# A change to a kernel

A Trainium2 kernel in raw Bass. Each change is traced through the code before it is run; then its result is given, and at the end why.

## The inputs

From the reference program:

~~~python
D_MODEL = 1024
BATCH = 1
SEQ = 512
DEPTH = 1
DEC_BATCH = 8
DEC_SEQ = 1
PAST_LEN = 256
PAGE_SIZE = 128
HEAD_DIM = 64
N_HEADS_A = 8
N_HEADS_B = 8
N_IDX_HEADS = 8
IDX_DIM = 64
TOPK_MAX = 256
D_FF = 4 * D_MODEL
Q_BLOCK = 128
FORGET_BIAS = 2.0
EPS = 1e-6
MASK_VALUE = -1e30
WIDTH_A = N_HEADS_A * HEAD_DIM
WIDTH_B = N_HEADS_B * HEAD_DIM
IN_SIZES = (WIDTH_A, WIDTH_A, WIDTH_A, WIDTH_B, WIDTH_B, WIDTH_B, N_IDX_HEADS * IDX_DIM, IDX_DIM, N_IDX_HEADS, N_HEADS_B, D_MODEL, D_MODEL)
D_IN = 3 * WIDTH_A + 3 * WIDTH_B + N_IDX_HEADS * IDX_DIM + IDX_DIM + N_IDX_HEADS + N_HEADS_B + 2 * D_MODEL
kernel_name = 'hybrid_dsa_fox_decode_step'
~~~

The reference program's inputs, by name, type and shape:

~~~text
x_prompt: float32 [1, 512, 1024]
x_sample: float32 [8, 1, 1024]
cache_k_a: float32 [1, 20, 128, 8, 64]
cache_v_a: float32 [1, 20, 128, 8, 64]
cache_k_idx: float32 [1, 20, 128, 64]
cache_k_b: float32 [1, 20, 128, 8, 64]
cache_v_b: float32 [1, 20, 128, 8, 64]
cache_logf_b: float32 [1, 20, 128, 8]
page_table: int32 [8, 2]
c_prompt: float32 [1, 1024]
c_sample: float32 [8, 1024]
w_ada: float32 [1, 1024, 6144]
b_ada: float32 [1, 6144]
g_norm1: float32 [1, 1024]
w_in: float32 [1, 1024, 5712]
b_forget: float32 [1, 8]
g_qa: float32 [1, 64]
g_ka: float32 [1, 64]
g_qb: float32 [1, 64]
g_kb: float32 [1, 64]
w_o_a: float32 [1, 512, 1024]
w_o_b: float32 [1, 512, 1024]
w_out: float32 [1, 1024, 1024]
g_norm2: float32 [1, 1024]
w_up: float32 [1, 1024, 4096]
w_down: float32 [1, 4096, 1024]
~~~

## The kernel

This version passes the check below. Parts that the changes do not touch are left out, as marked.

~~~python
from contextlib import ExitStack
import numpy as np
import concourse.bass as bass
from concourse import mybir
ALU = mybir.AluOpType
ACT = mybir.ActivationFunctionType
F32 = mybir.dt.float32
F32R = mybir.dt.float32r
I32 = mybir.dt.int32
AX_X = mybir.AxisListType.X
P = 128
DM = 1024
SEQ = 512
NS = 8
T = SEQ + NS
HALF = T // 2
H = 8
HD = 64
NCH = DM // P
QB = SEQ // P
PAGE = 128
NPAGE = 2
PAST = PAGE * NPAGE
L = PAST + 1
# ... lines 25 to 32 left out
QA, KA, VA, QBC, KBC, VBC, QI, KI, WI, FL, GA, GB = np.cumsum(
    [0, 512, 512, 512, 512, 512, 512, 512, 64, 8, 8, 1024]).tolist()
# ... lines 35 to 47 stand in the diff
        (4, 8), (4, 9), (4, 10), (4, 11),
        (8, 0), (8, 1), (8, 2)]
KEYS_AT = [2, 2, 3, 2, 3, 2, 2]
# ... lines 51 to 60 stand in the diff
            return tile
        n -= count
def landed_value(i):
    return 16 * sum(dma_count(j) for j in range(i % RAW, i + 1, RAW))
def par(i):
    return 0 if i < T_GATE + 4 else i % 2
def act_evac_value(i, half):
    return 2 * i + half + 1
def layer(nc, a):
    ctx = ExitStack()
    with ctx:
        def sem(name):
            return ctx.enter_context(nc.semaphore(name))
        place = {"at": nc.sbuf_base + 32}
        place["at"] -= place["at"] % 32
        def sb(name, shape, dt=F32, at=None):
            size = int(np.prod(shape[1:])) * 4
            size += -size % 32
            if at is None:
                at = place["at"]
                place["at"] += size
            return nc.alloc_sbuf_tensor_at(name, list(shape), dt, offset=at), at, at + size
        def new(name, shape, dt=F32):
            return sb(name, shape, dt)[0]
        ident = new("ident", [P, P])
        ones = new("ones", [P, P])
        dist = new("dist", [P, SEQ])
        cmask = new("cmask", [P, P])
# ... lines 89 to 95 stand in the diff
        bforget = new("bforget", [P, 1])
# ... lines 97 to 106 left out
        w_hi = new("w_hi", [P, SPL, NCH, P], F32R)
        w_lo = new("w_lo", [P, SPL, NCH, P], F32R)
# ... lines 109 to 145 left out
        assert place["at"] <= nc.sbuf_usable_end, (place["at"], nc.sbuf_usable_end)
# ... lines 147 to 149 left out
        isr, _, iss_at = sb("isr", [P, NS, NPAGE, H], F32, o_at + 4 * T * 4)
# ... lines 151 to 156 stand in the diff
        gate, _, rows_at = sb("gate", [P, 2 * NCH, T], F32, base)
        kv1, _, at = sb("kv1", [P, NPAGE, SEQ], F32, lg_at)
        prod0, _, at = sb("prod0", [P, NPAGE, SEQ], F32, at)
        prod1, _, at = sb("prod1", [P, NPAGE, SEQ], F32, at)
        ptz, _, at = sb("ptz", [P, 2 * NPAGE, 9 * NS * H], F32, at)
        qbc1, _, at = sb("qbc1", [P, SEQ], F32, at)
        lgs, _, at = sb("lgs", [P, 2, NPAGE, NS * H], F32, at)
        assert at <= pt_at + 4 * 4096, (at, pt_at)
        rows_l, _, at = sb("rows_l", [64, 2, L], F32, rows_at)
        rows_f, _, at = sb("rows_f", [64, L], F32, at)
        pself, _, at = sb("pself", [64, 2, H], F32, at)
        qbc0, _, at = sb("qbc0", [P, SEQ], F32, at)
# ... lines 169 to 171 left out
        om, _, at = sb("om", [64, 2, SEQ], F32, kv0_at)
        mix, _, at2 = sb("mix", [P, 2, 3, HALF], F32, at)
        u_hi, _, at2 = sb("u_hi", [P, 16, T], F32R, o_at)
        u_lo, _, at2 = sb("u_lo", [P, 16, T], F32R, at2)
        u_f, _, at2 = sb("u_f", [P, 4, HALF], F32, at2)
        xs8, _, at2 = sb("xs8", [P, 2, NS], F32, at2)
        y_tok, _, at2 = sb("y_tok", [P, QB, DM], F32, at2)
        y_stok, _, at2 = sb("y_stok", [NS, DM], F32, at2)
        assert at2 <= nc.sbuf_usable_end, (at2, nc.sbuf_usable_end)
        x_tok, _, e1 = sb("x_tok", [P, QB, DM], F32, base)
        x_stok, _, e1 = sb("x_stok", [NS, DM], F32, e1)
        cond, _, e1 = sb("cond", [9, DM], F32, e1)
        vec_rows, _, e1 = sb("vec_rows", [64, P], F32, e1)
        sig, _, e1 = sb("sig", [P, NCH * 9], F32, e1)
        nbuf, _, e1 = sb("nbuf", [P, 4, T], F32, e1)
# ... lines 187 to 192 stand in the diff
        zsm, _, e2 = sb("zsm", [P, T], F32, base)
        assert e2 <= base + 4096
        lf, _, e2 = sb("lf", [P, 4, T], F32, fd_at)
        assert e2 <= fd_at + 5 * 4 * SEQ
        bank = [ctx.enter_context(nc.psum_tensor(f"bank{i}", [P, SEQ], F32)) for i in range(8)]
# ... lines 198 to 202 left out
        ada_landed = [sem("ada_landed0"), sem("ada_landed1")]
        raw_landed = [sem(f"raw_landed{i}") for i in range(RAW)]
# ... lines 205 to 209 left out
        cond_ready = sem("cond_ready")
# ... lines 211 to 213 left out
        sq_ready = sem("sq_ready")
# ... lines 215 to 220 stand in the diff
        mod_ready = sem("mod_ready")
# ... lines 222 to 224 left out
        hi_ready = sem("hi_ready")
        lo_ready = sem("lo_ready")
        proj_done = sem("proj_done")
        act_evac = sem("act_evac")
        xs_ready = sem("xs_ready")
        dve_evac = sem("dve_evac")
# ... lines 231 to 275 left out
        kv_landed = [sem("kv_landed0"), sem("kv_landed1")]
# ... lines 277 to 308 left out
        ada_v = a["w_ada"][0].rearrange("(k p) n -> p k n", p=P)
        def tile_dmas(i):
            dst = raw[:, i % RAW]
            if i == T_SMALL:
                return [(dst[:, :, 0:HD], w_in_v[:, :, KI:KI + HD]), (dst[:, :, 64:64 + H], w_in_v[:, :, WI:WI + H]),
# ... lines 314 to 327 stand in the diff
                m = i - T_OUT
                return [(dst, wout_v[:, :, m * P:(m + 1) * P])]
            return [(dst, w_in_v[:, :, col:col + P])]
# ... lines 331 to 344 left out
        def _(sp):
# ... lines 346 to 361 left out
            sp.dma_start(x_tok[:, :, :], a["x_prompt"][0].rearrange("(t p) n -> p t n", p=P)).then_inc(x_landed, 16)
# ... lines 363 to 372 stand in the diff
                if i >= RAW:
                    sp.wait_ge(lo_ready, i - RAW + 1)
                for dst, src in tile_dmas(i):
                    sp.dma_start(dst, src).then_inc(raw_landed[i % RAW], 16)
            for i in range(RAW):
# ... lines 378 to 391 left out
            for i in range(NS * NPAGE):
# ... lines 393 to 395 left out
                sp.dma_start(lfp[:, i % 2, H * (i // 2):H * (i // 2) + H],
                             a["cache_logf_b"][0, bass.ds(pages[i], 1)].rearrange("o p d -> p (o d)")).then_inc(lfp_landed, 16)
            def sample_stores(m):
# ... lines 399 to 402 left out
                for j, name in ((1, ["k_b_s", "k_a_s"][m]), (2, ["v_b_s", "v_a_s"][m])):
# ... lines 404 to 410 stand in the diff
                    for hh in range(2):
                        sp.dma_start(fbc[:, p % 2, hh, :], negf_d[2 * c + hh].partition_broadcast(P)).then_inc(fbc_landed[p % 2], 16)
                load(first + 1 + RAW)
                load(first + 2 + RAW)
                sp.wait_ge(tok_ready, p + 1)
                dst = a[["k_b_p", "k_a_p"][m]][0, 0].rearrange("(t p) h d -> p t (h d)", p=P)
                sp.dma_start(dst[:, :, c * P:(c + 1) * P], tok[:, 1, :].rearrange("p (t c) -> p t c", t=QB)).then_inc(k_stored, 16)
                load(first + 3 + RAW)
                sp.wait_ge(v_ready, p + 1)
                dst = a[["v_b_p", "v_a_p"][m]][0, 0].rearrange("(t p) h d -> p t (h d)", p=P)
                sp.dma_start(dst[:, :, c * P:(c + 1) * P], v_tok[:, p % 2]).then_inc(v_stored, 16)
# ... lines 422 to 424 left out
                if p == 2:
# ... lines 426 to 431 stand in the diff
                m, b = unit // NS, unit % NS
                for pg in range(NPAGE):
                    sp.dma_start(dst[:, pg, :], a[which + "ba"[m]][0, bass.ds(pages[b * NPAGE + pg], 1)].rearrange("o p h d -> p (o h d)"))\
# ... lines 435 to 440 left out
            def load_values(v):
                if v < 2:
                    sp.wait_ge([prod_dve, prod_pool][v], NS)
                elif v < 4:
                    sp.wait_ge(prod_used, 2 * NS - 3 + v)
                else:
                    sp.wait_ge(pv_used, v - 3)
# ... lines 448 to 459 stand in the diff
                    if i == unit_tile(n - 2, keys_at):
# ... lines 461 to 494 left out
            def link(ins):
                steps[0] += 1
                ins.then_inc(pool_self, 1)
                pool.wait_ge(pool_self, steps[0])
# ... lines 499 to 569 left out
        def _(pe):
            mm, tr = nc.tensor.matmul, nc.tensor.transpose
# ... lines 572 to 585 left out
            def norm_sums(n):
                pe.wait_ge(consts, 2)
                for j in range(NCH):
                    pe.wait_ge(sq_ready, NCH * n + j + 1)
                    mm(bank[4][:, 0:HALF], ones[:, :], nrm[:, j % 2, 0:HALF], start=j == 0, stop=j == NCH - 1)
# ... lines 591 to 623 stand in the diff
                    x_h, x_l = src[0][:, k0 + k, n0:n0 + HALF], src[1][:, k0 + k, n0:n0 + HALF]
                    mm(out, w_hi[:, i % SPL, k, :], x_h, start=first and k == ks[0], stop=False)
                    mm(out, w_hi[:, i % SPL, k, :], x_l, start=False, stop=False)
                    end = mm(out, w_lo[:, i % SPL, k, :], x_h, start=False, stop=last and k == ks[-1])
                return end
            def project(i, half):
                if half == 0:
# ... lines 631 to 640 stand in the diff
                    pe.wait_ge(lg_ready, U - 1)
                if U % 8 == 0:
                    pe.wait_ge(back_read, 2 * p + 2)
                mm(bank[4 + U % 2][:, 0:width(qb)], q_pad[:, p % 2, hh, qb * P:(qb + 1) * P],
# ... lines 645 to 653 left out
            def values(p, hh):
# ... lines 655 to 658 left out
                for kb in range(QB):
                    last = mm(bank[7][64 * hh:64 * hh + 64, kb * P:SEQ], v_tok[:, p % 2, kb, 64 * hh:64 * hh + 64],
# ... lines 661 to 667 stand in the diff
                    else:
                        pe.wait_ge(v_ready, p)
                        before = sum(at[0] < p for at in SIDE)
                        if before:
                            pe.wait_ge(side_read, before)
                else:
                    pe.wait_ge(tok_read, 2 * p + kd)
# ... lines 675 to 692 left out
            def side_step(e):
                p, bk = SIDE[e][0], bank[2 + e % 2]
# ... lines 695 to 720 left out
            for i in range(T_PAIR):
                project(i, 0)
                project(i, 1)
                if i == 2:
                    pe.wait_ge(sm_ready, 3)
                    for t in range(QB):
# ... lines 727 to 733 stand in the diff
                    if p == 0:
                        if s == 0:
                            pe.wait_ge(act_evac, act_evac_value(T_PAIR - 1, 1))
# ... lines 737 to 750 left out
                    if p < N_PAIRS:
# ... lines 752 to 755 left out
                            to_features(p, 0)
# ... lines 757 to 762 stand in the diff
                pe.wait_ge(dist_ready, 1)
                mm(bank[6][0:64, 0:L], spread[:, :], srow[:, :], start=True, stop=True).then_inc(dist_spread, 1)
# ... lines 765 to 815 left out
            sample_outputs(1)
# ... lines 817 to 823 stand in the diff
                    if i >= T_WO + 2:
                        pe.wait_ge(dve_evac, 2 * (i - 2 - T_WO) + half + 1)
# ... lines 826 to 840 stand in the diff
            for q in range(2):
                with pe.Fori(0, 4) as it:
                    for b in range(4):
                        i = T_MLP + 32 * q + b
# ... lines 845 to 851 stand in the diff
                with pe.Fori(0, 4) as it:
                    for b in range(4):
                        i = T_MLP + 32 * q + 16 + b
                        kg, mb = b % 2, b // 2
                        pe.wait_ge(hi_ready, it * 4 + (i + 1))
                        pe.wait_ge(lo_ready, it * 4 + (i + 1))
                        for half in range(2):
                            if kg == 0:
                                pe.wait_ge(dve_evac, it * 4 + (32 + 16 * q + 2 * (mb - 2) + half + 1))
                            half_tile(i, half, bank[2 + half + 4 * mb][:, 0:HALF], src=(u_hi, u_lo), k0=8 * kg,
                                      first=kg == 0, last=kg == 1).then_inc(proj_done, 1)
# ... lines 863 to 871 left out
        def _(act):
            A = nc.scalar.activation
            steps = [0]
            def link(ins):
                steps[0] += 1
                ins.then_inc(act_self, 1)
                act.wait_ge(act_self, steps[0])
# ... lines 879 to 881 left out
            for j in range(0, NCH, 2):
                act.wait_ge(xt_done, j + 1)
                A(x_t[:, j, 0:SEQ], bank[j % 4][:, :], ACT.Copy).then_inc(xt_act, 1)
            def norm_act(n):
# ... lines 886 to 888 left out
                    A(nrm[:, j % 2, :], x_t[:, j, :], ACT.Square).then_inc(sq_ready, 1)
# ... lines 890 to 907 stand in the diff
                    A(h_hi[:, j, 0:SEQ], nrm[:, j % 2, 0:SEQ], ACT.Copy).then_inc(h_hi_ready, 1)
                act.wait_ge(nf_ready, (NCH + 1) * (n + 1))
                A(h_hi[:, :, SEQ:T], nsm[:, 0], ACT.Copy).then_inc(h_hi_ready, 1)
            round_h(0)
            def round_w(i):
                act.wait_ge(raw_landed[i % RAW], landed_value(i))
                if i >= SPL:
                    act.wait_ge(proj_done, 2 * (i - SPL + 1))
# ... lines 916 to 924 stand in the diff
                        act.wait_ge(tok_done, 3 * (p - 1) + kd + 1)
                    A(z[:, kd, 0:HALF], bank[0][:, 0:HALF], ACT.Copy).then_inc(act_evac, 1)
# ... lines 927 to 936 stand in the diff
                w = width(U % 4)
# ... lines 938 to 940 left out
            def store_pt(U):
# ... lines 942 to 945 left out
                A(p_t[:, hh, 0:qb + 1, qb * P:(qb + 1) * P], bank[6][:, 0:width(qb)].rearrange("p (k c) -> p k c", k=qb + 1),
                  ACT.Copy).then_inc(pt_ready, 1)
# ... lines 948 to 964 left out
            def store_v(p):
# ... lines 966 to 968 left out
                A(v_tok[:, p % 2], bank[2][:, :].rearrange("p (t c) -> p t c", t=QB), ACT.Copy).then_inc(v_ready, 1)
            def round_o(p):
                act.wait_ge(pv_done, 2 * p + 2)
                A(o_hi[:, p, 0:SEQ], bank[7][:, :], ACT.Copy).then_inc(o_hi_ready, 1)
            def relu_scores(n):
# ... lines 974 to 976 left out
                    act.wait_ge(idx_sum, n - 1)
# ... lines 978 to 983 stand in the diff
                if e < 4:
                    ins = A(ki_pt[:, 4 * e:4 * e + 4, :], bk[:, :].rearrange("p (a c) -> p a c", a=4), ACT.Copy)
                elif e == 4:
                    ins = A(isr[:, :, :, :].rearrange("p b g h -> p (b g h)"), bk[:, 0:P], ACT.Relu)
                elif e == 5:
# ... lines 989 to 994 left out
            for i in range(T_PAIR):
                for half in range(2):
# ... lines 997 to 1008 left out
                    last.then_inc(act_evac, 1)
                round_w(i + 2)
                if i == 1:
                    act.wait_ge(sm_ready, 1)
                    rows = slice(ROW_FL, ROW_FL + H)
                    link(A(lf[rows, 2, :], lf[rows, 1, :], ACT.Exp, scale=-1.0))
                    A(lf[rows, 3, :], lf[rows, 2, :], ACT.Ln, bias=1.0).then_inc(lf_step, 1)
                if i == 3:
                    act.wait_ge(smt_done, 1)
# ... lines 1018 to 1032 stand in the diff
                    else:
# ... lines 1034 to 1039 left out
                    if p < N_PAIRS:
# ... lines 1041 to 1044 left out
                            store_back(p, 0)
# ... lines 1046 to 1051 stand in the diff
            def row_exps():
# ... lines 1053 to 1056 left out
            def store_pts():
                act.wait_ge(pts_turned, 1)
                act.wait_ge(s_consts, 3)
                A(ptz[:, :, :].rearrange("p g (b x) -> p g b x", b=NS)[:, :, :, 0:H],
                  bank[6][:, 0:256].rearrange("p (g b h) -> p g b h", g=2 * NPAGE, b=NS), ACT.Copy).then_inc(pts_ready, 1)
                A(s8[:, 6:8, :].rearrange("p a h -> p (a h)"), bank[7][0:NS, 0:16], ACT.Copy).then_inc(pts_ready, 1)
            for i in range(T_GATE + 3, T_WO):
                if i == T_GATE + 11:
                    row_exps()
# ... lines 1066 to 1072 stand in the diff
                    act.wait_ge(act_evac, act_evac_value(T_WO - 1, 1))
# ... lines 1074 to 1080 stand in the diff
                    act.wait_ge(mf_ready, 2 * m + half + 1)
# ... lines 1082 to 1090 stand in the diff
                act.wait_ge(raw_landed[i % RAW], it * 16 + landed_value(i))
                act.wait_ge(proj_done, it * 8 + 2 * (i - SPL + 1))
                A(w_hi[:, i % SPL], raw[:, i % RAW], ACT.Copy).then_inc(hi_ready, 1)
            def up_tile(q, b, it):
                n = 32 * q + 2 * b
                for half in range(2):
                    act.wait_ge(proj_done, it * 8 + (2 * (T_MLP + 32 * q + b) + half + 1))
                    if q or b >= 2:
                        act.wait_ge(u_lo_ready, it * 8 + (n + half - 3))
                    A(u_f[:, 2 * (b % 2) + half, :], bank[half + 4 * ((T_MLP + b) % 2)][:, 0:HALF], ACT.Relu).then_inc(act_evac, 1)
# ... lines 1101 to 1131 left out
        def _(dve):
            steps = [0]
            def link(ins):
                steps[0] += 1
                ins.then_inc(dve_self, 1)
                dve.wait_ge(dve_self, steps[0])
# ... lines 1138 to 1145 left out
            def norm_root(n):
                dve.wait_ge(sq_used, NCH * (n + 1))
                dve.tensor_scalar(nbuf[:, 0, 0:HALF], bank[4][:, 0:HALF], 1.0 / DM, EPS, ALU.mult, ALU.add)
                dve.tensor_scalar(nbuf[:, 0, HALF:T], bank[5][:, 0:HALF], 1.0 / DM, EPS, ALU.mult, ALU.add).then_inc(ms_ready, 1)
                dve.wait_ge(rs_ready, n + 1)
                link(dve.tensor_tensor(nbuf[:, 2, :], nbuf[:, 0, :], nbuf[:, 1, :], ALU.mult))
                link(dve.tensor_tensor(nbuf[:, 2, :], nbuf[:, 2, :], nbuf[:, 1, :], ALU.mult))
# ... lines 1153 to 1170 stand in the diff
                def rest(j):
                    dve.wait_ge(h_hi_ready, (NCH + 1) * n + j + 1)
                    dve.tensor_tensor(h_lo[:, j, 0:SEQ], nrm[:, j % 2, 0:SEQ], h_hi[:, j, 0:SEQ].bitcast(F32),
                                      ALU.subtract).then_inc(h_lo_ready, 1)
                for j in range(NCH):
# ... lines 1176 to 1178 left out
                    dve.tensor_scalar(nrm[:, j % 2, 0:SEQ], nrm[:, j % 2, 0:SEQ], amul[:, j, 0:1],
                                      mod_t[:, shift + j, 0:1], ALU.mult, ALU.add).then_inc(nf_ready, 1)
# ... lines 1181 to 1190 left out
            def rest_w(i):
                dve.wait_ge(hi_ready, i + 1)
                dve.tensor_tensor(w_lo[:, i % SPL], raw[:, i % RAW], w_hi[:, i % SPL].bitcast(F32), ALU.subtract).then_inc(lo_ready, 1)
# ... lines 1194 to 1326 left out
            rows = slice(ROW_FL, ROW_FL + H)
# ... lines 1328 to 1338 left out
            dve.scalar_tensor_tensor(out=zsm[rows, :], in0=lf[rows, 0, :], scalar=0.0, in1=lf[rows, 3, :],
                                     op0=ALU.min, op1=ALU.subtract).then_inc(sm_ready, 2)
            dve.wait_ge(sm_ready, 3)
            link(dve.tensor_scalar(lf[rows, 0, :], zsm[rows, :], -1.0, None, ALU.mult))
            dve.tensor_tensor_scan(lf[rows, 1, 0:SEQ], ones[rows, 0:1].to_broadcast([H, SEQ]), lf[rows, 0, 0:SEQ], 0.0,
                                   ALU.mult, ALU.add).then_inc(negf_ready, 1)
            rest_w(4)
# ... lines 1346 to 1348 left out
            dve.wait_ge(sm_ready, 4)
# ... lines 1350 to 1356 stand in the diff
                        index_sum(2 * s + 1)
# ... lines 1358 to 1370 left out
                    if s in (2, 4, 6):
                        rest_w(first + 1 + s // 2)
                    if p < N_PAIRS:
                        if s in (2, 4):
# ... lines 1375 to 1380 stand in the diff
                        SAMPLE_STEPS[p, s]()
# ... lines 1382 to 1433 left out
            for i in range(T_GATE + 3, T_WO):
# ... lines 1435 to 1444 left out
                rest_w(i + 2)
            for m in range(2):
                own_features(m)
# ... lines 1448 to 1454 stand in the diff
                for half in range(2):
                    cols = slice(half * HALF, (half + 1) * HALF)
                    b = half + 4 * par(i)
                    dve.wait_ge(proj_done, 2 * i + half + 1)
                    dve.tensor_tensor(mix[:, half, 0, :], bank[b + 2][:, 0:HALF], gate[:, 2 * m, cols], ALU.mult)
                    dve.tensor_tensor(mix[:, half, 1, :], bank[b][:, 0:HALF], gate[:, 2 * m + 1, cols], ALU.mult).then_inc(dve_evac, 1)
                    dve.wait_ge(dve_evac, 2 * m + half + 1)
                    dve.tensor_tensor(mix[:, half, 2, :], mix[:, half, 0, :], mix[:, half, 1, :], ALU.add).then_inc(mf_ready, 1)
# ... lines 1463 to 1466 left out
            def add_gated(bk, half, m, vec, done):
# ... lines 1468 to 1470 left out
                if half:
                    dve.wait_ge(dve_evac, done * 2 + (2 * NCH + 1))
                    dve.tensor_tensor(xs8[:, 0:1, :], bk[:, n:HALF].unsqueeze(1), g[:, :, 1:9], ALU.mult).then_inc(xs_ready, 1)
                last = dve.scalar_tensor_tensor(out=xs, in0=bk[:, 0:n].unsqueeze(1), scalar=g[:, 0, 0:1], in1=xs,
                                                op0=ALU.mult, op1=ALU.add)
                if half:
# ... lines 1477 to 1482 stand in the diff
                for half in range(2):
                    dve.wait_ge(proj_done, 2 * i + half + 1)
                    add_gated(bank[half + 4 * par(i)], half, slice(m, m + 1), slice(16 + m, 17 + m), m)
            norm_root(1)
            norm_apply(1)
            def rest_loop(i, it):
                dve.wait_ge(hi_ready, it * 4 + (i + 1))
                dve.tensor_tensor(w_lo[:, i % SPL], raw[:, i % RAW], w_hi[:, i % SPL].bitcast(F32), ALU.subtract).then_inc(lo_ready, 1)
            for q in range(2):
                with dve.Fori(0, 4) as it:
                    for b in range(4):
# ... lines 1494 to 1500 stand in the diff
                            slot = 2 * (b % 2) + half
                            cols = slice(half * HALF, (half + 1) * HALF)
                            dve.wait_ge(u_hi_ready, it * 8 + (n + half + 1))
                            dve.tensor_tensor(u_lo[:, bass.ds(it * 4 + b, 1), cols], u_f[:, slot:slot + 1, :],
                                              u_hi[:, bass.ds(it * 4 + b, 1), cols].bitcast(F32), ALU.subtract).then_inc(u_lo_ready, 1)
# ... lines 1506 to 1532 left out
    for name, value in inputs.items():
# ... lines 1534 to 1541 left out
~~~

## The check

Each version is built for the chip and then run in the instruction-level simulator with its race detector on. The run must end, and the outputs must be finite and agree with the reference within bounds. A version can fail by a data race, a semaphore race, a deadlock, NaN or inf, wrong values, a read of memory that it has not written, or a refusal by the build. The simulator fills memory that was never written with NaN and refuses most reads of bytes that still belong to an earlier tile. The race detector takes semaphore waits and drains, with what follows from them, as order. Queue order serves between TensorE's matmuls and transposes, except in the row-tile case below; on another engine it does not order a compute instruction's write after an earlier compute instruction's read, whatever the distance. It also counts as data races, when nothing orders them, two engines on one PSUM bank and 32-partition quadrant, reads included; two matmuls from different row tiles of one tiling mode into one bank and quadrant; and two Pool instructions in which different Q7 cores both read or both write the same 16 partitions, the cores being counted from each operand's start partition. A wait on an engine's compute instruction covers its earlier compute instructions. Most reads of SBUF or PSUM bytes last written under another tensor's name are refused, padding included.

## Change 1, to the kernel above

~~~diff
--- before.py
+++ after.py
@@ -35,13 +35,16 @@
 N_PAIRS = 8
 T_SMALL, T_QI = 0, 1
 T_PAIR = T_QI + 4
-T_GATE = T_PAIR + 3 * N_PAIRS
+ADA_FROM = 5
+ADA_TILES = 6
+T_GATE = T_PAIR + 3 * N_PAIRS + ADA_TILES * (N_PAIRS - ADA_FROM + 1)
 T_WO = T_GATE + 2 * NCH
-T_OUT = T_WO + NCH
+T_ADA = T_WO + NCH
+T_OUT = T_ADA + NCH
 T_MLP = T_OUT + NCH
 RAW = 4
 SPL = 2
-ADA_BLOCKS = 12
+ADA_BLOCKS = 4
 ROW_FL = 96
 SIDE = [(2, 8), (2, 9), (2, 10), (2, 11),
         (3, 8), (3, 11),
@@ -51,10 +54,19 @@
 VALUES_AT = {13: 6, 14: 6, 15: 4}
 def pair_mixer(p):
     return p // 4, p % 4
+def first_tile(p):
+    return T_PAIR + 3 * p + ADA_TILES * max(0, p - ADA_FROM)
+def ada_tile(i):
+    if T_ADA <= i < T_OUT:
+        return ADA_TILES * (N_PAIRS + 1 - ADA_FROM) + i - T_ADA
+    for p in range(ADA_FROM, N_PAIRS + 1):
+        if first_tile(p) + 3 <= i < first_tile(p) + 3 + ADA_TILES:
+            return ADA_TILES * (p - ADA_FROM) + i - first_tile(p) - 3
+    return None
 def dma_count(i):
     if i == T_SMALL:
         return 3
-    return 2 if T_WO <= i < T_OUT else 1
+    return 2 if T_WO <= i < T_ADA else 1
 def unit_tile(n, slots):
     for tile, count in slots:
         if n < count:
@@ -89,7 +101,7 @@
         vec_t = new("vec_t", [P, 64])
         mod_t = new("mod_t", [P, 48, 9])
         amul = new("amul", [P, NCH, 9])
-        cond_t = new("cond_t", [P, NCH, 9])
+        cond_h = new("cond_h", [P, NCH, 18], F32R)
         g_col = new("g_col", [P, 2])
         gq = new("gq", [P, 2])
         gk_row = new("gk_row", [P, 2, HD])
@@ -151,6 +163,7 @@
         iss = sb("iss", [P, NS, NPAGE], F32, iss_at)[0]
         ts_a, _, kv0_at = sb("ts_a", [NS, 3, SEQ], F32, fbc_at)
         kv0, _, dist_at = sb("kv0", [P, NPAGE, SEQ], F32, kv0_at)
+        mod_row2 = sb("mod_row2", [18, 2, 2 * P], F32, kv0_at + 4 * SEQ)[0]
         sqs = sb("sqs", [NS, SEQ], F32, kv0_at)[0]
         dist_s, _, at = sb("dist_s", [NS, L], F32, dist_at)
         assert at <= lg_at
@@ -187,6 +200,7 @@
         nrm, _, e1 = sb("nrm", [P, 2, T], F32, e1)
         nsm, _, e1 = sb("nsm", [P, 2, NCH, NS], F32, e1)
         mod_row, _, e1 = sb("mod_row", [9, 2, SEQ], F32, e1)
+        cond_t, _, e1 = sb("cond_t", [P, NCH, 9], F32, e1)
         ada, _, e1 = sb("ada", [P, 2, NCH, SEQ], F32, o_at)
         assert e1 <= nc.sbuf_usable_end
         del e1
@@ -215,6 +229,8 @@
         sq_used = sem("sq_used")
         ms_ready = sem("ms_ready")
         rs_ready = sem("rs_ready")
+        cond_hi = sem("cond_hi")
+        cond_lo = sem("cond_lo")
         mod_done = sem("mod_done")
         mod_row_ready = sem("mod_row_ready")
         mod_turned = sem("mod_turned")
@@ -314,14 +330,17 @@
                         (dst[:, :, ROW_FL:ROW_FL + H], w_in_v[:, :, FL:FL + H])]
             if i < T_PAIR:
                 col = QI + (i - T_QI) * P
-            elif i < T_GATE:
-                p, kd = (i - T_PAIR) // 3, (i - T_PAIR) % 3
+            elif ada_tile(i) is not None:
+                col = ADA_BLOCKS * SEQ + ada_tile(i) * P
+                return [(dst, ada_v[:, :, col:col + P])]
+            elif i < first_tile(N_PAIRS):
+                p = max(p for p in range(N_PAIRS) if first_tile(p) <= i)
                 m, c = pair_mixer(p)
-                col = [[QBC, KBC, VBC], [QA, KA, VA]][m][kd] + c * P
+                col = [[QBC, KBC, VBC], [QA, KA, VA]][m][i - first_tile(p)] + c * P
             elif i < T_WO:
-                m, g = (i - T_GATE) // 2, (i - T_GATE) % 2
-                col = [GA, GB][g] + m * P
-            elif i < T_OUT:
+                j = i - (T_GATE if i >= T_GATE + 3 else first_tile(N_PAIRS))
+                col = [GA, GB][j % 2] + j // 2 * P
+            elif i < T_ADA:
                 m = i - T_WO
                 return [(dst[:, 0:4], wob_v[:, :, m * P:(m + 1) * P]), (dst[:, 4:8], woa_v[:, :, m * P:(m + 1) * P])]
             else:
@@ -363,10 +382,9 @@
             sp.dma_start(x_stok[:, :], a["x_sample"][:, 0, :]).then_inc(x_landed, 16)
             for b in range(2):
                 sp.dma_start(ada[:, b], ada_v[:, :, b * SEQ:(b + 1) * SEQ]).then_inc(ada_landed[b], 16)
-            with sp.Fori(1, ADA_BLOCKS // 2) as it:
-                for b in range(2):
-                    sp.wait_ge(mod_done, it * 2 + (b - 1))
-                    sp.dma_start(ada[:, b], ada_v[:, :, bass.ds((it * 2 + b) * SEQ, SEQ)]).then_inc(ada_landed[b], 16)
+            for b in range(2, ADA_BLOCKS):
+                sp.wait_ge(mod_done, b - 1)
+                sp.dma_start(ada[:, b % 2], ada_v[:, :, b * SEQ:(b + 1) * SEQ]).then_inc(ada_landed[b % 2], 16)
             def load(i):
                 if i == T_SMALL:
                     sp.wait_ge(zeroed, 1)
@@ -404,7 +422,7 @@
                     sp.dma_start(a[name][0, :, 0].rearrange("b h d -> b (h d)"), ts[:, j, :]).then_inc(stored, 16)
             for p in range(N_PAIRS):
                 m, c = pair_mixer(p)
-                first = T_PAIR + 3 * p
+                first = first_tile(p)
                 if m == 0:
                     if p >= 2:
                         sp.wait_ge(lg_ready, 8 * (p - 1))
@@ -426,6 +444,9 @@
                     sp.wait_ge(wi_stored, 16)
                     sp.dma_start(wbc[:, :, :], wi_d.rearrange("b h -> (b h)").partition_broadcast(P).rearrange("p (b h) -> p b h", h=H))\
                         .then_inc(wbc_landed, 16)
+                if p >= ADA_FROM:
+                    for i in range(first + 4 + RAW, first_tile(p + 1) + 1 + RAW):
+                        load(i)
                 if p == 6:
                     sample_stores(0)
             def load_pages(dst, which, unit, landed):
@@ -448,12 +469,13 @@
                 load_pages(vbuf[v % 4], "cache_v_", v, val_landed[v % 4])
             keys_at = [(T_GATE + 8 + j, count) for j, count in enumerate(KEYS_AT)]
             values_at = [(T_GATE + 5 + j, count) for j, count in VALUES_AT.items()]
-            for i in range(T_PAIR + 3 * N_PAIRS + RAW + 1, T_MLP):
+            for i in range(first_tile(N_PAIRS) + RAW + 1, T_MLP):
                 load(i)
                 if i == T_GATE + 8:
                     sample_stores(1)
                     sp.wait_ge(q_stored, 32)
                     sp.wait_ge(o_lo_ready, N_PAIRS)
+                    sp.wait_ge(mod_turned, ADA_BLOCKS + 12)
                     load_keys(0)
                     load_keys(1)
                 for n in range(2, 2 * NS):
@@ -591,33 +613,25 @@
                     mm(bank[5][:, 0:HALF], ones[:, :], nrm[:, j % 2, HALF:T], start=j == 0, stop=j == NCH - 1)\
                         .then_inc(sq_used, 1)
             norm_sums(0)
-            def ada_products(b, value, rows=None, room=None):
-                pe.wait_ge(ada_landed[b], value)
-                for k in range(NCH):
-                    if k == NCH - 1 and rows is not None:
-                        pe.wait_ge(mod_row_ready, rows)
-                        pe.wait_ge(mod_ready, room)
-                    last = mm(bank[b][0:9, :], cond_t[:, k, :], ada[:, b, k, :], start=k == 0, stop=k == NCH - 1)
-                last.then_inc(mod_done, 1)
-            def ada_turn(b):
-                for q in range(4):
-                    last = tr(bank[2 + b][:, 9 * q:9 * q + 9], mod_row[:, b, q * P:(q + 1) * P], ident[0:9, 0:9])
-                last.then_inc(mod_turned, 1)
             pe.wait_ge(cond_ready, 1)
             pe.wait_ge(xt_act, 4)
             pe.wait_ge(xt_dve, 5)
-            ada_products(0, 16)
-            ada_products(1, 16)
-            pe.wait_ge(mod_row_ready, 1)
-            ada_turn(0)
-            with pe.Fori(1, ADA_BLOCKS // 2) as it:
-                for b in range(2):
-                    pe.wait_ge(mod_row_ready, it * 2 + (b - 1))
-                    ada_products(b, it * 16 + 16, it * 2 + b, it * 2 - 1 + b)
-                    ada_turn(1 - b)
-            pe.wait_ge(mod_row_ready, ADA_BLOCKS)
-            pe.wait_ge(mod_ready, ADA_BLOCKS - 2)
-            ada_turn(1)
+            for b in range(ADA_BLOCKS + 1):
+                if b < ADA_BLOCKS:
+                    if b >= 2:
+                        pe.wait_ge(mod_row_ready, b - 1)
+                    pe.wait_ge(ada_landed[b % 2], 16 * (b // 2 + 1))
+                    for k in range(NCH):
+                        last = mm(bank[b % 2][0:9, :], cond_t[:, k, :], ada[:, b % 2, k, :], start=k == 0, stop=k == NCH - 1)
+                    last.then_inc(mod_done, 1)
+                if b >= 1:
+                    t = b - 1
+                    pe.wait_ge(mod_row_ready, t + 1)
+                    if t >= 2:
+                        pe.wait_ge(mod_ready, t - 1)
+                    for q in range(4):
+                        last = tr(bank[2 + t % 2][:, 9 * q:9 * q + 9], mod_row[:, t % 2, q * P:(q + 1) * P], ident[0:9, 0:9])
+                    last.then_inc(mod_turned, 1)
             def half_tile(i, half, out, ks=range(NCH), src=(h_hi, h_lo), k0=0, first=True, last=True):
                 n0 = half * HALF
                 for k in ks:
@@ -631,10 +645,34 @@
                     pe.wait_ge(hi_ready, i + 1)
                     pe.wait_ge(lo_ready, i + 1)
                 b = half + 4 * par(i)
-                if i >= 1:
+                if ada_tile(i - 1) is not None:
+                    pe.wait_ge(act_evac, 2 * i)
+                    pe.wait_ge(mod_ready, ADA_BLOCKS + (ada_tile(i - 1) + 1) // 2)
+                elif i >= 1:
                     before = i - 1 if par(i - 1) == par(i) else i - 2
                     pe.wait_ge(act_evac, act_evac_value(before, half))
                 half_tile(i, half, bank[b][:, 0:HALF]).then_inc(proj_done, 1)
+            def ada_pair(i, bk):
+                pe.wait_ge(hi_ready, i + 2)
+                pe.wait_ge(lo_ready, i + 2)
+                if i < T_WO:
+                    pe.wait_ge(act_evac, 2 * i)
+                elif i > T_ADA:
+                    pe.wait_ge(act_evac, 2 * (T_WO + i - T_ADA))
+                for k in range(NCH):
+                    last = mm(bk[0:18, 0:2 * P], cond_h[:, k, :], w_hi[:, :, k, :], start=k == 0, stop=k == NCH - 1)
+                    if k < NCH - 1:
+                        for j in ((k, k + 1) if k == NCH - 2 else (k,)):
+                            mm(bk[0:9, 0:2 * P], cond_h[:, j, 0:9], w_lo[:, :, j, :], start=False, stop=False)
+                last.then_inc(proj_done, 4)
+            def ada_turn(i, bk):
+                n = ada_tile(i) // 2
+                pe.wait_ge(act_evac, 2 * (i + 2) if i < T_WO else 2 * (T_WO + i + 2 - T_ADA))
+                pe.wait_ge(mod_ready, ADA_BLOCKS + n)
+                for u in range(2):
+                    at = (i + u) % SPL * P
+                    last = tr(bk[:, 18 * u:18 * u + 18], mod_row2[:, n % 2, at:at + P], ident[0:18, 0:18])
+                last.then_inc(mod_turned, 1)
             def scores(U):
                 p, hh, qb = U // 8, U // 4 % 2, U % 4
                 if U >= 2:
@@ -661,7 +699,7 @@
                               p_t[:, hh, kb, kb * P:SEQ], start=kb == 0, stop=kb == QB - 1)
                 last.then_inc(pv_done, 1)
             def to_tokens(p, kd):
-                pe.wait_ge(act_evac, act_evac_value(T_PAIR + 3 * p + kd, 1))
+                pe.wait_ge(act_evac, act_evac_value(first_tile(p) + kd, 1))
                 if kd == 0:
                     if p == 0:
                         pe.wait_ge(smt_ready, 1)
@@ -727,7 +765,7 @@
                         tr(bank[2][:, t * P:(t + 1) * P], zsm[:, t * P:(t + 1) * P], ident[:, :])
                     tr(bank[3][0:NS, 0:P], zsm[:, SEQ:T], ident[:, :]).then_inc(smt_done, 1)
             for p in range(N_PAIRS + 1):
-                first = T_PAIR + 3 * p
+                first = first_tile(p)
                 for s in range(12):
                     if s < 6:
                         project(first + s // 2, s % 2)
@@ -757,6 +795,12 @@
                         if s == 6:
                             to_tokens(p, 2)
                             to_features(p, 1)
+                    if p >= ADA_FROM and s >= 6:
+                        pair = first + 3 + 2 * ((s - 6) // 2)
+                        if s % 2 == 0:
+                            ada_pair(pair, bank[0])
+                        else:
+                            ada_turn(pair, bank[1])
                     if (p, s) in SIDE:
                         side_step(SIDE.index((p, s)))
             def spread_dist():
@@ -817,7 +861,7 @@
             pe.wait_ge(os_hi, 1)
             pe.wait_ge(os_lo, 1)
             pe.wait_ge(act_evac, act_evac_value(T_WO - 1, 1))
-            for i in range(T_WO, T_OUT):
+            for i in range(T_WO, T_ADA):
                 pe.wait_ge(hi_ready, i + 1)
                 pe.wait_ge(lo_ready, i + 1)
                 for half in range(2):
@@ -826,15 +870,21 @@
                     b = half + 4 * par(i)
                     half_tile(i, half, bank[b][:, 0:HALF], range(0, 4), (o_hi, o_lo))
                     half_tile(i, half, bank[b + 2][:, 0:HALF], range(4, 8), (o_hi, o_lo)).then_inc(proj_done, 1)
+            pe.wait_ge(dve_evac, 2 * (NCH - 1))
+            for i in range(T_ADA, T_OUT, 2):
+                ada_pair(i, bank[4])
+                ada_turn(i, bank[5])
             pe.wait_ge(mf_hi, 2 * NCH)
             pe.wait_ge(mf_lo, 2 * NCH)
             for i in range(T_OUT, T_MLP):
                 pe.wait_ge(hi_ready, i + 1)
                 pe.wait_ge(lo_ready, i + 1)
                 for half in range(2):
-                    pe.wait_ge(dve_evac, 2 * (i - 2 - T_WO) + half + 1)
+                    if i == T_OUT:
+                        pe.wait_ge(mod_ready, ADA_BLOCKS + 16)
+                    pe.wait_ge(dve_evac, 2 * (NCH + i - T_OUT - 2) + half + 1)
                     half_tile(i, half, bank[half + 4 * par(i)][:, 0:HALF]).then_inc(proj_done, 1)
-            pe.wait_ge(dve_evac, 2 * (T_MLP - T_WO))
+            pe.wait_ge(dve_evac, 4 * NCH)
             norm_sums(1)
             pe.wait_ge(h_hi_ready, 2 * (NCH + 1))
             pe.wait_ge(h_lo_ready, 2 * (NCH + 1))
@@ -845,7 +895,7 @@
                         pe.wait_ge(hi_ready, it * 4 + (i + 1))
                         pe.wait_ge(lo_ready, it * 4 + (i + 1))
                         for half in range(2):
-                            pe.wait_ge(act_evac, it * 8 + (2 * T_WO + 32 * q + 2 * (b - 2) + half + 1))
+                            pe.wait_ge(act_evac, it * 8 + (2 * (T_WO + NCH) + 32 * q + 2 * (b - 2) + half + 1))
                             half_tile(i, half, bank[half + 4 * (i % 2)][:, 0:HALF]).then_inc(proj_done, 1)
                 pe.wait_ge(u_hi_ready, 32 * (q + 1))
                 pe.wait_ge(u_lo_ready, 32 * (q + 1))
@@ -890,18 +940,18 @@
                 act.wait_ge(ms_ready, n + 1)
                 link(A(nbuf[:, 1, :], nbuf[:, 0, :], ACT.Ln))
                 A(nbuf[:, 1, :], nbuf[:, 1, :], ACT.Exp, scale=-0.5).then_inc(rs_ready, 1)
+            act.wait_ge(cond_ready, 1)
+            A(cond_h[:, :, 0:9], cond_t[:, :, :], ACT.Copy).then_inc(cond_hi, 1)
             act.wait_ge(xt_act, 4)
             act.wait_ge(xt_dve, 5)
             norm_act(0)
             def mod_rows(b, value):
                 act.wait_ge(mod_done, value)
                 A(mod_row[:, b, :], bank[b][0:9, :], ACT.Copy).then_inc(mod_row_ready, 1)
-            mod_rows(0, 1)
-            mod_rows(1, 2)
-            with act.Fori(1, ADA_BLOCKS // 2) as it:
-                for b in range(2):
-                    act.wait_ge(mod_turned, it * 2 + (b - 1))
-                    mod_rows(b, it * 2 + (b + 1))
+            for t in range(ADA_BLOCKS):
+                if t >= 2:
+                    act.wait_ge(mod_turned, t - 1)
+                mod_rows(t % 2, t + 1)
             def round_h(n):
                 for j in range(NCH):
                     act.wait_ge(nf_ready, (NCH + 1) * n + j + 1)
@@ -916,9 +966,9 @@
                 A(w_hi[:, i % SPL], raw[:, i % RAW], ACT.Copy).then_inc(hi_ready, 1)
             def keep_samples(i, b, chunk):
                 A(z_s[:, chunk, :], bank[b][:, HALF - NS:HALF], ACT.Copy)
-            def store_z(i, half):
-                p, kd = (i - T_PAIR) // 3, (i - T_PAIR) % 3
+            def store_z(p, kd, half):
                 m, c = pair_mixer(p)
+                i = first_tile(p) + kd
                 act.wait_ge(proj_done, 2 * i + half + 1)
                 if half == 0:
                     if p >= 1:
@@ -927,10 +977,9 @@
                 else:
                     A(z[:, kd, HALF:SEQ], bank[1][:, 0:SEQ - HALF], ACT.Copy)
                     A(z_s[:, 12 * m + 4 * kd + c, :], bank[1][:, SEQ - HALF:HALF], ACT.Copy).then_inc(act_evac, 1)
-            def store_gate(i, half):
-                j = i - T_GATE
+            def store_gate(i, j, half):
                 act.wait_ge(proj_done, 2 * i + half + 1)
-                if i < T_GATE + 3:
+                if j < 3:
                     act.wait_ge(k_stored, 16 * N_PAIRS)
                 A(gate[:, j, half * HALF:(half + 1) * HALF], bank[half + 4 * par(i)][:, 0:HALF], ACT.Copy).then_inc(act_evac, 1)
             def exps(U):
@@ -978,6 +1027,11 @@
                 if n < 2:
                     act.wait_ge(smt_done, 1)
                 A(rbuf[:, n % 2, 0:w], bank[4 + n % 2][:, 0:w], ACT.Relu).then_inc(idx_relu, 1)
+            def ada_rows(i, bk):
+                n = ada_tile(i) // 2
+                act.wait_ge(proj_done, 2 * (i + 2))
+                act.wait_ge(mod_turned, ADA_BLOCKS + n - 1)
+                A(mod_row2[:, n % 2, :], bk[0:18, 0:2 * P], ACT.Copy).then_inc(act_evac, 4)
             def side_store(e):
                 bk = bank[2 + e % 2]
                 act.wait_ge(side_done, e + 1)
@@ -1018,15 +1072,15 @@
                     A(abias[:, :], bank[2][:, :], ACT.Copy)
                     A(sm_tok_s[:, :], bank[3][0:NS, 0:P], ACT.Copy).then_inc(smt_ready, 1)
             for p in range(N_PAIRS + 1):
-                first = T_PAIR + 3 * p
+                first = first_tile(p)
                 for s in range(12):
                     if s in (2, 4, 6):
                         round_w(first + 1 + s // 2)
                     if s < 6:
                         if p < N_PAIRS:
-                            store_z(first + s // 2, s % 2)
+                            store_z(p, s // 2, s % 2)
                         else:
-                            store_gate(first + s // 2, s % 2)
+                            store_gate(first + s // 2, s // 2, s % 2)
                     if p == 0:
                         relu_scores(2 * s)
                         relu_scores(2 * s + 1)
@@ -1046,6 +1100,11 @@
                         if s == 6:
                             store_back(p, 1)
                             store_v(p)
+                    if p >= ADA_FROM and s >= 7 and s % 2:
+                        pair = first + 3 + 2 * ((s - 7) // 2)
+                        ada_rows(pair, bank[0])
+                        round_w(pair + 2)
+                        round_w(pair + 3)
                     before = (p, s - 1) if s else (p - 1, 11)
                     if before in SIDE:
                         side_store(SIDE.index(before))
@@ -1066,7 +1125,7 @@
                 if i == T_GATE + 12:
                     store_pts()
                 for half in range(2):
-                    store_gate(i, half)
+                    store_gate(i, i - T_GATE, half)
                 round_w(i + 2)
             for j in range(2 * NCH):
                 if j == 0:
@@ -1074,7 +1133,7 @@
                 A(gate[:, j, :], gate[:, j, :], ACT.Sigmoid).then_inc(gates_ready, 1)
             act.wait_ge(os_done, 2)
             A(o_hi[:, :, SEQ:T], bank[6][:, 256:256 + 8 * NS].rearrange("p (c b) -> p c b", b=NS), ACT.Copy).then_inc(os_hi, 1)
-            for i in range(T_WO, T_OUT):
+            for i in range(T_WO, T_ADA):
                 m = i - T_WO
                 round_w(i + 2)
                 for half in range(2):
@@ -1082,9 +1141,13 @@
                     if m == 0 and half == 0:
                         act.wait_ge(proj_done, 2 * T_WO)
                     A(h_hi[:, m, half * HALF:(half + 1) * HALF], mix[:, half, 2, :], ACT.Copy).then_inc(mf_hi, 1)
+            for i in range(T_ADA, T_OUT, 2):
+                ada_rows(i, bank[4])
+                round_w(i + 2)
+                round_w(i + 3)
             for i in range(T_OUT, T_MLP):
                 round_w(i + 2)
-            act.wait_ge(dve_evac, 2 * (T_MLP - T_WO))
+            act.wait_ge(dve_evac, 4 * NCH)
             norm_act(1)
             round_h(1)
             def round_loop(i, it):
@@ -1153,18 +1216,24 @@
                 link(dve.tensor_scalar(nbuf[:, 2, :], nbuf[:, 2, :], -0.5, 1.5, ALU.mult, ALU.add))
                 link(dve.tensor_tensor(nbuf[:, 1, :], nbuf[:, 1, :], nbuf[:, 2, :], ALU.mult))
             norm_root(0)
+            dve.wait_ge(cond_hi, 1)
+            dve.tensor_tensor(cond_h[:, :, 9:18], cond_t[:, :, :], cond_h[:, :, 0:9].bitcast(F32), ALU.subtract).then_inc(cond_lo, 1)
             def mod_add(b, block_at, value):
                 dve.wait_ge(mod_turned, value)
                 dve.tensor_tensor(mod_t[:, block_at, :], bank[2 + b][:, 0:36].rearrange("p (q c) -> p q c", c=9),
                                   vec_t[:, block_at].unsqueeze(2).to_broadcast([P, 4, 9]), ALU.add).then_inc(mod_ready, 1)
-            mod_add(0, slice(0, 4), 1)
-            mod_add(1, slice(4, 8), 2)
-            with dve.Fori(1, ADA_BLOCKS // 2) as it:
-                for b in range(2):
-                    mod_add(b, bass.ds(it * 8 + 4 * b, 4), it * 2 + (b + 1))
+            for t in range(ADA_BLOCKS):
+                mod_add(t % 2, slice(4 * t, 4 * t + 4), t + 1)
+            def mod_pair(i, bk):
+                n = ada_tile(i) // 2
+                at = slice(4 * ADA_BLOCKS + 2 * n, 4 * ADA_BLOCKS + 2 * n + 2)
+                turned = bk[:, 0:36].rearrange("p (u c) -> p u c", u=2)
+                dve.wait_ge(mod_turned, ADA_BLOCKS + n + 1)
+                link(dve.tensor_tensor(mod_t[:, at, :], turned[:, :, 0:9], vec_t[:, at].unsqueeze(2).to_broadcast([P, 2, 9]), ALU.add))
+                dve.tensor_tensor(mod_t[:, at, :], mod_t[:, at, :], turned[:, :, 9:18], ALU.add).then_inc(mod_ready, 1)
             def norm_apply(n):
                 shift, scale = 24 * n, 24 * n + 8
-                dve.wait_ge(mod_ready, ADA_BLOCKS)
+                dve.wait_ge(mod_ready, ADA_BLOCKS + 12 * n)
                 link(dve.tensor_scalar(amul[:, :, :], mod_t[:, scale:scale + NCH, :], 1.0, None, ALU.add))
                 link(dve.tensor_tensor(amul[:, :, :], amul[:, :, :],
                                        vec_t[:, 48 + 8 * n:56 + 8 * n].unsqueeze(2).to_broadcast([P, NCH, 9]), ALU.mult))
@@ -1350,7 +1419,7 @@
             rest_w(5)
             rest_w(6)
             for p in range(N_PAIRS + 1):
-                first = T_PAIR + 3 * p
+                first = first_tile(p)
                 for s in range(12):
                     if p == 0:
                         index_sum(2 * s)
@@ -1375,6 +1444,11 @@
                             mean_squares(p, s // 2 - 1)
                         if s in (3, 5):
                             normalize(p, s // 2 - 1)
+                    if p >= ADA_FROM and s >= 7 and s % 2:
+                        pair = first + 3 + 2 * ((s - 7) // 2)
+                        rest_w(pair + 2)
+                        rest_w(pair + 3)
+                        mod_pair(pair, bank[1])
                     if 1 <= p <= 4:
                         top_round(12 * (p - 1) + s)
                     if (p, s) in SAMPLE_STEPS:
@@ -1448,7 +1522,7 @@
             dve.wait_ge(os_hi, 1)
             dve.tensor_tensor(o_lo[:, :, SEQ:T], bank[6][:, 256:256 + 8 * NS].rearrange("p (c b) -> p c b", b=NS),
                               o_hi[:, :, SEQ:T].bitcast(F32), ALU.subtract).then_inc(os_lo, 1)
-            for i in range(T_WO, T_OUT):
+            for i in range(T_WO, T_ADA):
                 m = i - T_WO
                 rest_w(i + 2)
                 dve.wait_ge(gates_ready, 2 * m + 2)
@@ -1477,6 +1551,11 @@
                     dve.wait_ge(xs_ready, done + 1)
                     last = dve.tensor_tensor(x_t[:, m, SEQ:T], x_t[:, m, SEQ:T], xs8[:, 0:1, :], ALU.add)
                 last.then_inc(dve_evac, 1)
+            for i in range(T_ADA, T_OUT, 2):
+                rest_w(i + 2)
+                rest_w(i + 3)
+                mod_pair(i, bank[5])
+            dve.wait_ge(mod_ready, ADA_BLOCKS + 16)
             for i in range(T_OUT, T_MLP):
                 m = i - T_OUT
                 rest_w(i + 2)
@@ -1494,7 +1573,7 @@
                         n = 32 * q + 2 * b
                         for half in range(2):
                             uf = u_f[:, 2 * (b % 2) + half, :]
-                            dve.wait_ge(act_evac, it * 8 + (2 * T_WO + n + half + 1))
+                            dve.wait_ge(act_evac, it * 8 + (2 * (T_WO + NCH) + n + half + 1))
                             dve.tensor_tensor(uf, uf, uf, ALU.mult).then_inc(u_sq, 1)
                         rest_loop(T_MLP + 32 * q + b + 2, it)
                         for half in range(2):
~~~

### Trace

1. Hunks in order.
- Constants: 24 conditioning tiles sit inside pairs 5..8 and 8 more sit at T_ADA; `ADA_BLOCKS` 12→4; `first_tile`, `ada_tile`, `dma_count`.
- SBUF: `cond_h` [P,8,18] F32R replaces permanent `cond_t`, which moves to the end of the e1 overlay; `mod_row2` [18,2,256] at `kv0_at + 4*SEQ`.
- Semaphores `cond_hi`, `cond_lo`.
- SP: tile columns, unrolled block loads, extra loads for p>=5, a `mod_turned` wait before the keys.
- PE: unrolled prologue, `project` wait, `ada_pair`, `ada_turn` (banks 0/1, later 4/5), `dve_evac`/`act_evac` counts.
- ACT: `cond_h` hi half, unrolled rows, `store_z`/`store_gate` indices, `ada_rows`, added `round_w`.
- DVE: `cond_h` lo half, unrolled `mod_add`, `mod_pair`, added `rest_w`, counts.

2. Numbers. first_tile gives 20, 29, 38, 47 for p=5..8. T_GATE=53, T_WO=69, T_ADA=77, T_OUT=85, T_MLP=93. Gate tiles 0..2 are 47..49, conditioning tiles 50..55, gate tile 3 is 56 = T_GATE+3. `j = i - (T_GATE if i >= T_GATE + 3 else first_tile(N_PAIRS))` gives 0, 1, 2, then 3. Columns: 2048 + 31*128 + 128 = 6144, which is all 48 blocks. T_MLP was 61; 93 has the same residue mod 4 and mod 2, so the loops' raw slots and banks stay aligned.

3. Is every tile loaded once, in order? p=4 loads 22, 23, 24. p=5 loads 25, 26, 27, then `range(first + 4 + RAW, first_tile(p + 1) + 1 + RAW)` = 28..33. p=6 begins at 34. p=7 ends at 51, and the final loop starts at 47+5=52. Closed.

4. Is every tile rounded once? p=4 rounds 19, 20, 21. p=5 rounds 22, 23, 24 at s=2, 4, 6, then 25..30 at s=7, 9, 11. p=6 begins at 31. p=8 ends at 57, and the gate loop's `round_w(i + 2)` begins at 58. T_WO ends at 78, T_ADA does 79..86, T_OUT begins at 87. `rest_w` follows the same pattern.

5. Prologue. Block 2: SP waits `mod_done` 1 (block 0's products done); PE waits `mod_row_ready` 1 (bank 0 read) and `ada_landed[0]` 32. Turn t=2 waits `mod_ready` 1, and ACT's row 2 waits `mod_turned` 1. Turn t=3 waits `mod_row_ready` 4, so banks 0 and 1 are free for `project(0)`. Nothing waits in a circle.

6. Does PE read `cond_h` unordered, since it never waits on `cond_lo`? DVE writes the low half before `mod_add(0)`, and PE waits `mod_ready` 2 at t=3. A wait on an engine's compute instruction covers its earlier compute instructions. The high half precedes `mod_row_ready`. DVE waits `cond_hi` before reading it. Closed.

7. `ada_pair(23, bank[0])` at p=5, s=6. It waits hi/lo 25 (tile 24 is done at s=6) and `act_evac` 46, which covers ACT's read of bank 0 for tile 22. Matmul order: hi k=0 with start, lo 0, ..., hi 6, lo 6 and lo 7, hi 7 with stop and `proj_done` +4. The 9-row matmuls stay in quadrant 0, and their bits were set by the 18-row start. Rows 0..8 hold hi·hi + hi·lo, rows 9..17 lo·hi; this drops only lo·lo.

8. Does the tile order flip within the pair? `w_hi[:, :, k, :]` places slot 0 first; tile 23 is in slot 1. `at = (i + u) % SPL * P` reads 128 for u=0, so tile 23 comes first. The operand is [P,2,128] against an output of [18,256]: 256 elements each, in one bank. The Trainium skill does not say that a builder wants equal ranks; the step stride of 1024 is ordinary.

9. `ada_rows(23)`: n=0; `proj_done` 50 is met by tile 22's 46 plus 4. `act_evac` goes 46→50, the value `ada_turn` awaits. Middle, n=2 (tile 27): `mod_turned` 5 means n=0 was turned, so slot 0 is free. Last before the gates, n=11 (tile 54): `act_evac` 112. `project(56)` waits 112 and `mod_ready` 4+24//2=16, so DVE has left bank 1. `project(57)` has par 1 and goes to banks 4/5.

10. `mod_pair`: at = 16+2n, blocks 16..47 over n=0..15. Each instruction has one PSUM input; `link` orders the in-place second add. PE's next turn waits `ADA_BLOCKS + n`, so bank 1 (and later bank 5) is never shared.

11. Can steps 6 to 11 deadlock? PE's turn at s=7 needs ACT's `ada_rows` at s=7, which needs the pair issued at s=6. PE's pair at s=8 needs the rounds of ACT and DVE at s=7. In each step the new calls follow the old work, except side steps; a side store runs one ACT step later, after `ada_rows`. Load 29 needs lo 26, produced at s=7, and tile 29 is rounded at s=11. `sample_stores(0)` now comes after load 42, which needs lo 39, reached at p=6, s=11. Does DVE wait for those stores earlier? The sample steps are left out; no printed line waits on them there.

12. `mod_row2` bytes are kv0_at+2048..+4096. `sqs` ends at +2048. `fbc_at`+6144 is kv0_at, and four 2048-byte fbc rows end exactly at +2048, so those two do not overlap it. The neighbour beyond fbc is left out. `kv0` is loaded after `mod_turned` 16 = 4+12, all early turns. Later `om` covers the same bytes; ACT waits `os_done` 2 before `ada_rows(77)`, after PE's sample outputs. Each slot is rewritten in full before its transpose, so no stale name is read.

13. `cond_t` ends at base+42752; growth is a few hundred bytes, and the asserts guard the ends. Its PE reads end in the prologue, before the overlay's later users; the layout of base is left out.

14. T_ADA. Banks 4/5 were last used by tile 75 (par 1), whose evacuation is `dve_evac` 14 = 2*(NCH-1). Tile 76 is in banks 0..3. Pair 79 waits `act_evac` 2*(69+2)=142 = 138+4. End: 154 = 2*(T_WO+NCH), the base that the MLP waits now use. T_OUT tile 85 (banks 4/5) waits `mod_ready` 20 and `dve_evac` 13/14; tile 86 waits 15/16, which frees tile 76's banks; tile 87 waits 17/18. The total is 32 = 4*NCH, matching the unchanged MLP `dve_evac` base.

15. Modulation consumers. `norm_apply(0)` uses blocks 0..15, ready at 4. Gates 16..23 are read after DVE's own wait for 20. `norm_apply(1)` uses 24..39, ready at 16. `proj_done` advances two per tile throughout, so the MLP constants in T_MLP hold.

16. Weighing. No printed line fails. The riskiest access is `mod_row2` over the fbc/kv0 neighbourhood: `sp.wait_ge(mod_turned, ADA_BLOCKS + 12)` closes it against the keys, `act.wait_ge(os_done, 2)` against `om`. What remains uncertain lies in left-out lines: the buffer after fbc, waits of the sample steps, and the builder's view of the 3-D moving operand. The forecast is a pass.

Verdict before the run: it passes the check (chance of passing: 74 in 100).

### Result

The version passed the check.

## Why change 1 passed

A near version failed with a data race:

~~~text
RaceCondition: Single-core race (core 0)
WRITE(kv0_110) without proper synchronization with prior op READ(mod_row2_111) which is PE instruction #2404, but this WRITE is only synchronized with PE instructions through #2402. The current op is SDMA packets on HWDGE queue of SP (qSPDynamicHW) engines 0,1,2,3,4,5,6,7,8,9,10,11,12,13,14,15 (#171 on engine 0).
Prior Instruction I-4329 :  PE Matmult out=[dt.float32@bank1_set+18:[[512, 128], [1, 18]]] in=[dt.float32@ident_49_set:[[128, 18], [1, 18]], dt.float32@mod_row2_111_set+384:[[512, 18], [1, 128]]] start_tensor_calc=True stop_tensor_calc=True is_transpose=True tile_size=(32, 128) tile_position=(0, 0)  update:S[mod_turned]++1
[cut]
~~~

From that version to this one:

~~~diff
--- before.py
+++ after.py
@@ -476,4 +476,5 @@
                     sp.wait_ge(q_stored, 32)
                     sp.wait_ge(o_lo_ready, N_PAIRS)
+                    sp.wait_ge(mod_turned, ADA_BLOCKS + 12)
                     load_keys(0)
                     load_keys(1)
~~~

The easiest place to break was the reuse of `mod_row2`'s bytes. It sits at `kv0_at + 4 * SEQ`, inside `kv0`, whose row spans 4096 bytes, and `load_keys` writes page keys over it by DMA. The line that keeps this right is `sp.wait_ge(mod_turned, ADA_BLOCKS + 12)`: four prologue turns plus the twelve turns n=0..11 make 16, so every early transpose has read its rows.

The near version lacks only that wait. Its message names the pair: a DMA on the SP queue writing `kv0_110` against PE instruction #2404, a transpose reading `mod_row2_111` at +384 into bank 1 at +18. That is slot 1, second tile (u=1), with n odd and i even; it is likely the turn of pair 54, n=11, the last before the keys.

The remaining waits stop just short. Before the keys, `load(61)` waits `lo_ready` 58, which needs tile 57 rounded, and `round_w(57)` waits `proj_done` 112, the end of `ada_pair(54)`. The two transposes come after it, which fits "only synchronized with PE instructions through #2402".

The deciding rule comes from the check: waits and drains give order. A DMA write therefore needs a wait covering the transpose that read the bytes.

On a chip. No chip run of this version is shown, and a pass in the simulator leaves that open.

The trace in hindsight. The forecast was right. Step 12 decided it: it placed `mod_row2` at kv0_at+2048..+4096, saw that `kv0` is loaded over it, and closed the overlap with `mod_turned` 16 = 4+12; step 16 named that line again. The near run confirms that the risk is real. The run contradicts no step, but two steps misread the printed code, harmlessly. Step 13 says that the asserts guard the ends, yet the line for `ada` sets `e1` again from `o_at` before `assert e1 <= nc.sbuf_usable_end`, so no printed assert checks where `cond_t` ends. Step 11 excepts side steps, but `SIDE` has no entry with p>=5 and s>=6, while the call `SAMPLE_STEPS[p, s]()` does stand after the new DVE calls. Steps 11, 12, 13 and 16 leave the sample steps, the buffer beyond fbc and the layout of `base` to left-out lines, and step 8 leaves open how a builder takes the [P,2,128] operand. The pass settles the build's acceptance of that operand and shows no race or deadlock from those places in the simulator.

To carry over. When a new buffer is laid over bytes that a later DMA refills, check that the DMA's queue waits on the last instruction that reads the buffer, here the transpose, because waits reaching only the matmul just before it are not enough.
